# A change to a kernel

A Trainium2 kernel in Tile. Each change is traced through the code before it is run; then its result is given, and at the end why.

## The inputs

From the reference program:

~~~python
D_MODEL = 2048
BATCH = 1
SEQ = 256
DEPTH = 1
N_MIXERS = 3
HEAD_DIM = 64
N_HEADS = D_MODEL // HEAD_DIM
BRANCH = N_HEADS * HEAD_DIM
N_KV_A = N_HEADS // 8
KV_A = N_KV_A * HEAD_DIM
WINDOW = 128
BLOCK = 128
NORM_EPS = 1e-6
NEG = -1e30
A_COLS = BRANCH + 2 * KV_A + BRANCH
B_COLS = 4 * BRANCH
C_COLS = 4 * BRANCH + N_HEADS
CHUNK = 64
Q_BLOCK = 128
EPS = 1e-6
NEG_INF = -1e30
MLA_HEADS = 16
MLA_Q_RANK = 768
MLA_KV_RANK = 512
MLA_NOPE = 128
MLA_ROPE = 64
MLA_V = 128
MLA_QK = MLA_NOPE + MLA_ROPE
ROPE_THETA = 10000.0
DIFF_HEADS = 8
DIFF_HEAD_DIM = 128
DIFF_V = 2 * DIFF_HEAD_DIM
N_BRANCH = 2
MLA_MIX = MLA_HEADS * MLA_V
DIFF_MIX = DIFF_HEADS * DIFF_V
D_FF = -(-8 * D_MODEL // (3 * 256)) * 256
IN_SIZES = (MLA_Q_RANK, MLA_KV_RANK, MLA_ROPE,
            DIFF_HEADS * 2 * DIFF_HEAD_DIM, DIFF_HEADS * 2 * DIFF_HEAD_DIM, DIFF_MIX,
            N_BRANCH * D_MODEL)
D_IN = sum(IN_SIZES)
_drawn_inputs = setup_inputs
def setup_inputs(seed=0):
    out = dict(first_inputs(seed))
    for name, value in second_inputs(seed + 1).items():
        if name != "x":
            out[name + "_2"] = value
    return out
def setup_inputs(seed=0):
    import zlib
    import numpy as np
    out = dict(_drawn_inputs(seed))
    spreads = {}
    factors = {'g_post': 3.282,
     'attn_norm_g_2': 4.602,
     'b_gate_2': 25.136,
     'q_norm_g_2': 8.0,
     'kv_norm_g_2': 8.0,
     'lambda_k2_2': 7.221,
     'diff_norm_g_2': 28.549,
     'ffn_norm_g_2': 5.144,
     'final_norm_g_2': 7.875}
    for name, (base, spread) in spreads.items():
        noise = np.random.default_rng([zlib.crc32(name.encode()), seed]).standard_normal(out[name].shape)
        drawn = base * np.exp(spread * noise) if base else spread * noise
        out[name] = __import__('jax').numpy.asarray(drawn.astype(out[name].dtype))
    for name, factor in factors.items():
        out[name] = (out[name] * factor).astype(out[name].dtype)
    return out
~~~

## The kernel

This version passes the check below. Lines that stand in the diff are not repeated here, as marked.

~~~python
import math
from contextlib import ExitStack
import numpy as np
import concourse.bass as bass
import concourse.tile as tile
from concourse import mybir
from concourse._compat import with_exitstack
F32 = mybir.dt.float32
F32R = mybir.dt.float32r
AF = mybir.ActivationFunctionType
ALU = mybir.AluOpType
P = 128
S = 256
D = 2048
KD = D // P
DFF = 5632
KF = DFF // P
EPS = 1e-6
BIG = 3.0e38
CH = 16
HALF = 8
N_TILES = 5440
N_CHUNK = N_TILES // CH
G_PRE, G_POST, G_ATTN, G_Q, G_KV, G_FFN, B_GATE, G_DIFF, N_COLS = 0, 16, 32, 48, 54, 58, 74, 106, 108
C_ID, C_ROT, C_COS, C_SIN, C_DA, C_DM, C_DD, N_CST = 0, 128, 256, 512, 768, 1152, 1536, 1920
# ... lines 26 to 62 stand in the diff
        self.active = []
        self.count = 0
        self.ticks = 0
        self.every = 8
        self.apart = 2
    def add(self, work):
        self.queue.append(work)
    def tiles(self, n):
        self.count += n
        if self.count >= self.every:
            self.count = 0
            self.tick()
    def tick(self):
        self.ticks += 1
        for u in self.active:
            if self.ticks - u[1] >= self.apart:
                break
        else:
            if not self.queue:
                return
            u = [self.queue.pop(0), 0]
            self.active.append(u)
        u[1] = self.ticks
        if next(u[0], self) is self:
            self.active.remove(u)
    def drain(self):
        while self.queue or self.active:
            self.tick()
@with_exitstack
def block_kernel(ctx, tc, order, w, xt, cols, bc, fg, cst, out):
    nc = tc.nc
    const = ctx.enter_context(tc.tile_pool(name="const", bufs=1))
    up = ctx.enter_context(tc.tile_pool(name="units", bufs=1))
    raw = ctx.enter_context(tc.tile_pool(name="raw", bufs=3))
    split = ctx.enter_context(tc.tile_pool(name="split", bufs=4))
    small = ctx.enter_context(tc.tile_pool(name="small", bufs=1))
    psum = ctx.enter_context(tc.tile_pool(name="psum", bufs=1, space=bass.MemoryType.PSUM))
    W = Weights(tc, w, raw, split)
    between = Interleave()
    def unit(name, dt=F32):
        return up.tile([P, 512], dt, name=name, tag="u", bufs=NU)
    def sm(name, n=4):
# ... lines 105 to 129 stand in the diff
    nc.vector.memset(mhalf, -0.5)
    def gcol(base, i):
        return colt[:, base + i:base + i + 1]
# ... lines 133 to 144 stand in the diff
            self.i = 0
            self.acc = None
        def add(self, src):
            self.i += 1
            self.last = unit("sq")[:, 0:src.shape[-1]]
            nc.scalar.activation(out=self.last, in_=src, func=AF.Square)
            if self.acc is None:
                self.acc = self.last
            elif self.i < self.n:
                tt(self.acc, self.acc, self.last, ALU.add)
        def sums(self):
            ps = bank("t")
            ops = [(tb, p[:, o + tb * P:o + tb * P + P])
                   for p in (self.acc, self.last) for o in range(0, p.shape[-1], S) for tb in range(2)]
            for j, (tb, a) in enumerate(ops):
# ... lines 160 to 182 stand in the diff
        mm(ps[:, 0:S], lo, hl[:, 0:S], False, last)
        between.tiles(1)
    def gemm(name, m, acts):
        ps = bank("g")
        n = len(acts)
        for k in range(n):
            tile3(ps, name, k * P, m * P, acts[k], k == 0, k == n - 1)
        return ps
    def gemm4(name, ms, acts):
        pp = [bank("g"), bank("g"), bank("s"), bank("s")]
        n = len(acts)
        for k in range(n):
# ... lines 195 to 200 stand in the diff
        for j in range(4, n):
            yield j, gemm(name, m0 + j, acts)
    def nat3(o, hl, tb, hi, lo, first, last):
        xh = hl[:, tb * P:tb * P + P]
        xl = hl[:, S + tb * P:S + tb * P + P]
        mm(o, xh, hi, first, False)
        mm(o, xh, lo, False, False)
        mm(o, xl, hi, False, last)
    def gemm_nat(name, col, acts):
        pp = [bank("g") for _ in range(2)]
        n = len(acts)
        for k in range(n):
            hi, lo = W.take(name, k * P, col, 4)
            for tb in range(2):
                nat3(pp[tb], acts[k], tb, hi, lo, k == 0, k == n - 1)
            between.tiles(4)
        return pp
    def total(o, ps):
        nc.scalar.copy(out=o, in_=ps[:, S:])
        tt(o, o, ps[:, 0:S], ALU.add)
    def scaled(o, ps, rb):
        total(o, ps)
        tt(o, o, rb, ALU.mult)
    def scores(parts, ps):
        n = len(parts)
        for j, (q, k) in enumerate(parts):
            mm(ps[:, 0:P], q[:, 0:P], k[:, 0:P], j == 0, False)
        for j, (q, k) in enumerate(parts):
            mm(ps[:, P:384], q[:, P:S], k[:, 0:S], False, j == n - 1)
    def exps(ps, table, scale, negmax, sums, init):
        t = unit("prob")[:, 0:384]
        for qb, (a, b) in enumerate(((0, P), (P, 384))):
            nc.vector.tensor_tensor_reduce(out=t[:, a:b], in0=ps[:, a:b], in1=table[:, a:b], scale=-scale,
                                           scalar=init, op0=ALU.add, op1=ALU.min,
                                           accum_out=negmax[:, qb:qb + 1])
        for qb, (a, b) in enumerate(((0, P), (P, 384))):
# ... lines 237 to 258 stand in the diff
        for j in range(2):
            tile3(ps_k[j], "in_a", k * P, D + j * P, h[k], k == 0, k == KD - 1)
# ... lines 261 to 280 stand in the diff
        negmax, sums, t = sm("negmax"), sm("sums"), sm("tiny")
        p = []
        for e in range(2):
            ps = bank("s")
            rng = slice(64 * e, 64 * e + 64)
            scores([(q[rng], k_a[rng, kt * S:kt * S + S])], ps)
            slope = 2.0 ** (-8.0 * (heads[e] + 1) / 32)
            bias = unit("bias")[:, 0:384]
            nc.scalar.activation(out=bias, in_=tab_a, func=AF.Copy, scale=8.0 * slope)
            p.append(exps(ps, bias, 0.125, negmax[:, 2 * e:2 * e + 2], sums[:, 2 * e:2 * e + 2],
                          negsink[:, heads[e]:heads[e] + 1]))
        for e in range(2):
            nc.vector.tensor_scalar(out=t[:, 2 * e:2 * e + 2], in0=negmax[:, 2 * e:2 * e + 2],
                                    scalar1=sinks[:, heads[e]:heads[e] + 1], scalar2=None, op0=ALU.add)
        nc.scalar.activation(out=t, in_=t, func=AF.Exp)
        rec = sm("rec")
        tt(rec, t, sums, ALU.add)
        nc.vector.reciprocal(out=rec, in_=rec)
        for e in range(2):
            nc.scalar.activation(out=p[e][:, 0:P], in_=p[e][:, 0:P], func=AF.Copy, scale=rec[:, 2 * e:2 * e + 1])
# ... lines 301 to 307 stand in the diff
        for e in range(2):
            mm(ps[64 * e:64 * e + 64, 0:S], vs[2 * e], pts[e][:, 0:S], True, False)
# ... lines 310 to 325 stand in the diff
        nc.vector.scalar_tensor_tensor(out=z, in0=z, scalar=0.5, in1=half(o_a[j // 2], j), op0=ALU.mult, op1=ALU.mult)
        split_scaled(z, None, hl)
        g.append(hl)
    for j in range(16):
        ps = gemm("in_a", 20 + j, h)
        if j % 2 == 0:
            z2, th2 = unit("z"), unit("th")
        z, th = half(z2, j), half(th2, j)
# ... lines 334 to 363 stand in the diff
    rot_m = unit("rot_m")
# ... lines 365 to 390 stand in the diff
    def latent(banks, n, gbase, rb):
        sq = Squares(n)
        acts = []
        for m, ps in banks:
            t = unit("c")[:, 0:S]
            total(t, ps)
            sq.add(t)
            hl = unit(f"c{gbase}_{m}", F32R)
            split_scaled(t, gcol(gbase, m), hl)
            acts.append(hl)
        r = const.tile([P, 2], F32, name=f"lat_r{gbase}")
        def finish():
            tt(r, rstd(sq.sums(), n * P, r2sq), r_2, ALU.mult)
            rows(r, rb)
        return acts, r, finish
    def rotate(a):
        ps = bank("t")
        mm(ps[:, 0:S], rot, a, True, True)
        b = unit("rope_t")[:, 0:S]
# ... lines 410 to 429 stand in the diff
        negmax, sums, rec = sm("negmax"), sm("sums"), sm("rec")
        ps = bank("s")
        rng = slice(64 * (head % 2), 64 * (head % 2) + 64)
        scores([(qn, kn), (qr[rng], kr[rng])], ps)
        p = exps(ps, tab_m, scale_m, negmax, sums, BIG)
        nc.vector.reciprocal(out=rec[:, 0:2], in_=sums[:, 0:2])
        nc.scalar.activation(out=p[:, 0:P], in_=p[:, 0:P], func=AF.Copy, scale=rec[:, 0:1])
        nc.vector.tensor_scalar(out=p[:, P:384], in0=p[:, P:384], scalar1=rec[:, 1:2], scalar2=None, op0=ALU.mult)
        yield
        pt = transposed(p)
        yield
        ps = bank("t")
        mm(ps[:, 0:S], v[0], pt[:, 0:S], True, False)
# ... lines 443 to 457 stand in the diff
            ps = gemm("uk", 4 * u + i, ckv)
            if i % 2 == 0:
                kn.append(unit("k_n"))
            scaled(half(kn[-1], i), ps, rb_kv)
        pp = gemm_nat("uv", u * 512, ckv)
        v = []
        for tb in range(2):
            t = unit("v_m")
            nc.scalar.activation(out=t, in_=pp[tb], func=AF.Copy, scale=r_kv[:, tb:tb + 1])
# ... lines 467 to 473 stand in the diff
        between.add(rope_q(qr))
        qn = []
        for i in range(4):
            ps = gemm("uq", 4 * u + i, cq)
            if i % 2 == 0:
                qn.append(unit("q_n"))
            scaled(half(qn[-1], i), ps, rb_q)
            between.add(attend_m(4 * u + i, half(qn[-1], i), half(qr, i // 2), half(kn[i // 2], i),
                                 [t[:, i * P:i * P + P] for t in v]))
    y_d = [None] * 16
    scale_d = 1.0 / math.sqrt(128.0)
    g_d = const.tile([P, 2], F32, name="g_d")
    nc.vector.tensor_scalar(out=g_d, in0=colt[:, G_DIFF:G_DIFF + 2], scalar1=0.8, scalar2=None, op0=ALU.mult)
    tab_d = unit("tab_d")[:, 0:384]
    nc.scalar.dma_start(out=tab_d, in_=cst[:, C_DD:C_DD + 384])
    def attend_d(head, q, k, v):
        negmax, sums, rec = sm("negmax"), sm("sums"), sm("rec")
        slope = 2.0 ** -(head + 1)
        bias = unit("bias")[:, 0:384]
        nc.scalar.activation(out=bias, in_=tab_d, func=AF.Copy, scale=slope / scale_d)
        p = []
        for m in range(2):
            ps = bank("s")
            scores([(half(q, m), half(k, m))], ps)
            p.append(exps(ps, bias, scale_d, negmax[:, 2 * m:2 * m + 2], sums[:, 2 * m:2 * m + 2], BIG))
        nc.vector.reciprocal(out=rec, in_=sums)
        nc.vector.tensor_scalar(out=rec[:, 2:4], in0=rec[:, 2:4], scalar1=neglam, scalar2=None, op0=ALU.mult)
        for qb, (a, b) in enumerate(((0, P), (P, 384))):
            nc.scalar.activation(out=p[1][:, a:b], in_=p[1][:, a:b], func=AF.Copy, scale=rec[:, 2 + qb:3 + qb])
            nc.vector.scalar_tensor_tensor(out=p[0][:, a:b], in0=p[0][:, a:b], scalar=rec[:, qb:qb + 1],
                                           in1=p[1][:, a:b], op0=ALU.mult, op1=ALU.add)
        yield
        pt = transposed(p[0])
        yield
        ps = bank("t")
        mm(ps[:, 0:S], pt[:, 0:P], v[0], True, False)
        mm(ps[:, S:], pt[:, P:S], v[0], False, False)
        mm(ps[:, S:], pt[:, S:384], v[1], False, True)
        o = unit("o_d")
        ms = sm("ms_d", 2)
        for qb in range(2):
            nc.scalar.activation(out=half(o, qb), in_=half(ps, qb), func=AF.Square, accum_out=ms[:, qb:qb + 1])
        r = rstd(ms, S)
        for qb in range(2):
            nc.vector.tensor_scalar(out=half(o, qb), in0=half(ps, qb), scalar1=r[:, qb:qb + 1], scalar2=None,
                                    op0=ALU.mult)
        yield
        ps = bank("t")
        for dt in range(2):
            for qb in range(2):
                nc.tensor.transpose(out=ps[:, dt * S + qb * P:dt * S + qb * P + P],
                                    in_=o[:, qb * S + dt * P:qb * S + dt * P + P], identity=ident)
        for dt in range(2):
            y_d[2 * head + dt] = unit(f"y_d{2 * head + dt}", F32R)
            split_scaled(half(ps, dt), g_d[:, dt:dt + 1], y_d[2 * head + dt])
    hb = const.tile([P, 32], F32, name="hb")
    nc.vector.tensor_scalar(out=hb, in0=colt[:, B_GATE:B_GATE + 32], scalar1=0.5, scalar2=None, op0=ALU.mult)
    def gate(m, o):
        ps = gemm("gate", m, h)
        scaled(o, ps, rb_2)
        nc.scalar.activation(out=o, in_=o, func=AF.Tanh, scale=0.5, bias=hb[:, m:m + 1])
    mer = []
    for u in range(4):
        qk = []
        for c in (0, 16):
            for i in range(4):
                ps = gemm("dqk", c + 4 * u + i, h)
                if i % 2 == 0:
                    qk.append(unit("qk_d"))
                scaled(half(qk[-1], i), ps, rb_2)
        pp = gemm_nat("dv", u * 512, h)
        v = []
        for tb in range(2):
            t = unit("v_d")
            nc.scalar.activation(out=t, in_=pp[tb], func=AF.Copy, scale=r_2[:, tb:tb + 1])
            v.append(t)
        if u == 0:
            between.drain()
        for i in range(2):
            between.add(attend_d(2 * u + i, qk[i], qk[2 + i], [half(t, i) for t in v]))
        if u == 0:
            for m in range(16):
                if m % 2 == 0:
                    t2, m2 = unit("gate"), unit("m")
                gate(m, half(t2, m))
                ps = gemm("mla", m, y_m)
                t = half(m2, m)
                total(t, ps)
                nc.vector.scalar_tensor_tensor(out=t, in0=half(t2, m), scalar=1.0, in1=t, op0=ALU.add, op1=ALU.mult)
                mer.append(t)
    gates = []
    for m in range(16):
        if m % 2 == 0:
            t2 = unit("gate")
        gate(16 + m, half(t2, m))
        gates.append(half(t2, m))
    between.drain()
    mg = []
    for m in range(16):
        ps = gemm("diff", m, y_d)
        if m % 2 == 0:
            t2 = unit("md")
        t = half(t2, m)
        total(t, ps)
        nc.vector.scalar_tensor_tensor(out=t, in0=gates[m], scalar=1.0, in1=t, op0=ALU.add, op1=ALU.mult)
        tt(t, t, mer[m], ALU.add)
        hl = unit(f"mg{m}", F32R)
        nc.scalar.activation(out=hl[:, 0:S], in_=t, func=AF.Copy, scale=0.5)
        nc.vector.scalar_tensor_tensor(out=hl[:, S:], in0=t, scalar=0.5, in1=hl[:, 0:S].bitcast(F32),
                                       op0=ALU.mult, op1=ALU.subtract)
        mg.append(hl)
    sq = Squares(16)
    x2 = []
    h = []
    for m, ps in blocks("out", 0, 16, mg):
        t = x1[m]
        tt(t, t, ps[:, 0:S], ALU.add)
        tt(t, t, ps[:, S:], ALU.add)
        x2.append(t)
        hl = unit(f"h3_{m}", F32R)
        split_scaled(t, gcol(G_FFN, m), hl)
        h.append(hl)
        sq.add(t)
    rb = unit("rb_3")[:, 0:S]
# ... lines 598 to 603 stand in the diff
            for tb in range(2):
                yield
                ps = bank("t")
                for i in range(4):
                    nc.tensor.transpose(out=ps[:, i * P:i * P + P], in_=x2[4 * cb + i][:, tb * P:tb * P + P],
                                        identity=ident)
                t = unit("x2n")
                nc.scalar.copy(out=t, in_=ps)
                x2n.append(t)
    between.every, between.apart = 16, 1
    between.add(after_out())
    act = []
    for m in range(0, KF):
        if m == 0:
            b4 = gemm4("ffn", [0, KF, 1, KF + 1], h)
        t = unit("ffn")
        zg, zu = t[:, 0:S], t[:, S:]
        ps = b4[2 * m] if m < 2 else gemm("ffn", m, h)
        scaled(zg, ps, rb)
        nc.scalar.activation(out=zg, in_=zg, func=AF.Silu)
        ps = b4[2 * m + 1] if m < 2 else gemm("ffn", KF + m, h)
        total(zu, ps)
        tt(zu, zu, zg, ALU.mult)
        hl = unit(f"act{m}", F32R)
        split_scaled(zu, None, hl)
# ... lines 629 to 656 stand in the diff
def _constants():
    c = np.zeros((P, N_CST), np.float32)
    c[:, C_ID:C_ID + P] = np.eye(P)
    for b in (0, 64):
        for i in range(32):
            c[b + 32 + i, C_ROT + b + i] = -1.0
            c[b + i, C_ROT + b + 32 + i] = 1.0
    inv = np.float32(10000.0) ** (-np.arange(0, 64, 2, dtype=np.float32) / np.float32(64))
    ang = (np.arange(S, dtype=np.float32)[:, None] * inv[None, :]).astype(np.float32)
    for b in range(4):
        c[b * 32:b * 32 + 32, C_COS:C_COS + S] = np.cos(ang).T
        c[b * 32:b * 32 + 32, C_SIN:C_SIN + S] = np.sin(ang).T
    q = np.arange(P)[:, None]
    k = np.arange(S)[None, :]
    for q0, o, n in ((0, 0, P), (P, P, S)):
        qq, kk = q + q0, k[:, :n]
        dist = qq - kk
        c[:, C_DA + o:C_DA + o + n] = np.where((dist >= 0) & (dist < 128), -dist, -1e30)
        ok = kk // 64 <= qq // 64
        c[:, C_DM + o:C_DM + o + n] = np.where(ok, 0.0, -1e30)
        c[:, C_DD + o:C_DD + o + n] = np.where(ok, -np.abs(dist), -1e30)
    return c
def _columns(v):
    return np.asarray(v, np.float32).reshape(-1, P).T
def _matrices(i):
    pairs = []
    for j in range(16):
        kt = j // 8
        for hd in (16 * kt + j % 8, 16 * kt + 8 + j % 8):
            pairs.extend(range(hd * 64, hd * 64 + 64))
    pairs = np.array(pairs)
    in_a, in_2 = i["w_in_a"][0], i["w_in_2"][0]
    uq = i["w_uq_2"][0].reshape(768, 16, 192)
    ukv = i["w_ukv_2"][0].reshape(512, 16, 256)
    kpe = in_2[:, 1280:1344]
    ffn = np.concatenate([i["w_ffn_gate_2"][0], i["w_ffn_up_2"][0]], axis=1)
    return {
        "in_a": np.concatenate([in_a[:, :2048][:, pairs], in_a[:, 2048:2560], in_a[:, 2560:][:, pairs]], axis=1),
        "out_a": i["w_out_a"][0][pairs],
        "in_2": in_2[:, :1280],
        "kpe": np.concatenate([kpe, kpe], axis=1),
        "dqk": in_2[:, 1344:5440],
        "dv": in_2[:, 5440:7488],
        "gate": in_2[:, 7488:],
        "uq": np.concatenate([uq[:, :, :128].reshape(768, -1), uq[:, :, 128:].reshape(768, -1)], axis=1),
        "uk": ukv[:, :, :128].reshape(512, -1),
        "uv": ukv[:, :, 128:].reshape(512, -1),
        "mla": i["w_mla_proj_2"][0],
        "diff": i["w_diff_proj_2"][0],
        "out": i["w_out_2"][0],
        "ffn": ffn,
        "down": i["w_ffn_down_2"][0],
    }
def kernel(**inputs):
    import concourse.bacc as _bacc
    from concourse.bass_utils import run_bass_kernel_spmd as _run
    i = {k: np.asarray(v) for k, v in inputs.items() if 0 not in np.asarray(v).shape}
    nc = _bacc.Bacc("TRN2", target_bir_lowering=False, num_devices=1)
    arrays = {
        "xt": np.ascontiguousarray(i["x"][0].T.reshape(KD, P, S).transpose(1, 0, 2)),
        "cols": np.ascontiguousarray(np.concatenate([_columns(i[n]) for n in (
            "g_pre", "g_post", "attn_norm_g_2", "q_norm_g_2", "kv_norm_g_2", "ffn_norm_g_2", "b_gate_2",
            "diff_norm_g_2")], axis=1)),
        "bc": np.tile(np.concatenate([i[n].reshape(-1) for n in (
            "sinks_a", "lambda_q1_2", "lambda_q2_2", "lambda_k1_2", "lambda_k2_2")])[None], (P, 1)),
        "fg": np.tile(i["final_norm_g_2"].reshape(1, D), (P, 1)),
        "cst": _constants(),
    }
    shapes = {"w": (N_CHUNK, P, CH * P), **{n: a.shape for n, a in arrays.items()}}
    ap = {n: nc.dram_tensor(n, s, F32, kind="ExternalInput").ap() for n, s in shapes.items()}
    out = nc.dram_tensor("out", (S, D), F32, kind="ExternalOutput").ap()
    order = []
    with tile.TileContext(nc) as tc:
        block_kernel(tc, order, ap["w"], ap["xt"], ap["cols"], ap["bc"], ap["fg"], ap["cst"], out)
    assert len(order) <= N_CHUNK * CH, len(order)
    mats = _matrices(i)
    w = np.zeros((N_CHUNK, P, CH * P), np.float32)
    for n, (name, r, c) in enumerate(order):
        o = (n % CH) * P
        w[n // CH, :, o:o + P] = mats[name][r:r + P, c:c + P]
    arrays["w"] = w
    res = _run(nc, [arrays], core_ids=[0])
    return res.results[0]["out"].reshape(1, S, D)
~~~

## The check

Each version is built for the chip and then run in the instruction-level simulator with its race detector on. The run must end, and the outputs must be finite and agree with the reference within bounds. A version can fail by a data race, a semaphore race, a deadlock, NaN or inf, wrong values, a read of memory that it has not written, or a refusal by the build. The simulator fills memory that was never written with NaN and refuses most reads of bytes that still belong to an earlier tile. Tile gives a tile its slot at its first write; tiles of one tag take their slots in the order in which the code first writes them, while other ready work may be reordered; a deadlock over slots is found when the kernel is built.

## Change 1, to the kernel above

~~~diff
--- before.py
+++ after.py
@@ -26,37 +26,77 @@
 class Weights:
     def __init__(self, tc, w, raw, split):
         self.nc = tc.nc
+        self.tc = tc
         self.w = w
         self.raw = raw
         self.split = split
         self.order = []
         self.loaded = {}
-        self.step = None
-    def load(self, c, halves=(0, 1)):
+        self.halves = {}
+        self.pinned = ()
+        self.fine = 0
+    def load(self, c, first=0, n=CH):
         if c not in self.loaded:
             self.loaded[c] = self.raw.tile([P, CH * P], F32, name="w_raw", tag="w_raw", bufs=3)
         t = self.loaded[c]
-        a, b = halves[0] * HALF * P, (halves[-1] + 1) * HALF * P
+        a, b = first * P, (first + n) * P
         self.nc.sync.dma_start(out=t[:, a:b], in_=self.w[c][:, a:b])
+    def pin(self, after, until):
+        i = len(self.order)
+        self.pinned = range(i + after, i + until)
+    def cut(self, i, parts=None):
+        if i in self.halves:
+            return
+        nc = self.nc
+        c = i // CH
+        if c not in self.loaded:
+            self.load(c)
+        o = (i % CH) * P
+        src = self.loaded[c][:, o:o + HALF * P]
+        if o:
+            self.loaded.pop(c)
+        if parts is not None:
+            self.halves[i] = parts
+            for j, (hi, lo) in enumerate(parts):
+                q = slice(j * HALF * P // 2, (j + 1) * HALF * P // 2)
+                nc.scalar.copy(out=hi, in_=src[:, q])
+                nc.vector.tensor_tensor(out=lo, in0=src[:, q], in1=hi.bitcast(F32), op=ALU.subtract)
+            return
+        hi = self.split.tile([P, HALF * P], F32R, name="w_hi", tag="w_hi", bufs=4)
+        lo = self.split.tile([P, HALF * P], F32R, name="w_lo", tag="w_lo", bufs=4)
+        n_cut = 2 if i < self.fine else 1
+        for j in range(n_cut):
+            q = slice(j * HALF * P // n_cut, (j + 1) * HALF * P // n_cut)
+            a = nc.scalar.copy(out=hi[:, q], in_=src[:, q])
+            b = nc.vector.tensor_tensor(out=lo[:, q], in0=src[:, q], in1=hi.bitcast(F32)[:, q], op=ALU.subtract)
+            if i in self.pinned:
+                self.tc.keep_in_program_order(a)
+                self.tc.keep_in_program_order(b)
+        self.halves[i] = [(hi, lo)]
     def take(self, name, row, col, n=1):
-        nc = self.nc
         i = len(self.order)
-        if i % CH == 0:
-            if i // CH not in self.loaded:
-                self.load(i // CH)
-            self.cur = self.loaded.pop(i // CH)
         if i % HALF == 0:
-            o = (i % CH) * P
-            src = self.cur[:, o:o + HALF * P]
-            self.hi = self.split.tile([P, HALF * P], F32R, name="w_hi", tag="w_hi", bufs=4)
-            self.lo = self.split.tile([P, HALF * P], F32R, name="w_lo", tag="w_lo", bufs=4)
-            nc.scalar.copy(out=self.hi, in_=src)
-            nc.vector.tensor_tensor(out=self.lo, in0=src, in1=self.hi.bitcast(F32), op=ALU.subtract)
+            self.cut(i)
+            if i + HALF in self.pinned:
+                self.cut(i + HALF)
+            self.cur = self.halves.pop(i)
         assert i % HALF + n <= HALF
         for j in range(n):
             self.order.append((name, row, col + j * P))
-        o = (i % HALF) * P
-        return self.hi[:, o:o + n * P], self.lo[:, o:o + n * P]
+        per = HALF // len(self.cur)
+        o = (i % per) * P
+        return tuple(t[:, o:o + n * P] for t in self.cur[i % HALF // per])
+class Lazy:
+    def __init__(self, n, make):
+        self.n = n
+        self.make = make
+        self.made = []
+    def __len__(self):
+        return self.n
+    def __getitem__(self, k):
+        while len(self.made) < min(k + 2, self.n):
+            self.made.append(self.make(len(self.made)))
+        return self.made[k]
 class Interleave:
     def __init__(self):
         self.queue = []
@@ -105,25 +145,33 @@
         return small.tile([P, n], F32, name=name, tag="sm", bufs=16)
     def bank(tag):
         return psum.tile([P, 512], F32, name=f"ps_{tag}", tag=tag, bufs={"g": 4, "s": 2, "t": 2}[tag])
+    def half(t, i):
+        return t[:, (i % 2) * S:(i % 2) * S + S]
+    def pin(ins):
+        tc.keep_in_program_order(ins)
     def mm(o, a, b, start, stop):
         nc.tensor.matmul(out=o, lhsT=a, rhs=b, start=start, stop=stop, skip_group_check=True)
     def tt(o, a, b, op):
         nc.vector.tensor_tensor(out=o, in0=a, in1=b, op=op)
     colt = const.tile([P, N_COLS], F32, name="colt")
-    nc.scalar.dma_start(out=colt, in_=cols)
-    x_t = []
-    for i in range(8):
-        t = unit(f"x_t{i}")
-        nc.sync.dma_start(out=t.rearrange("p (a b) -> p a b", a=2), in_=xt[:, 2 * i:2 * i + 2, :])
-        x_t.append(t)
-        if i < 6:
-            W.load(i // 2, (i % 2,))
+    x_t = [unit(f"x_t{i}") for i in range(8)]
+    def load_x(k):
+        nc.sync.dma_start(out=half(x_t[k // 2], k), in_=xt[:, k, :])
+    load_x(0)
+    nc.sync.dma_start(out=colt, in_=cols)
+    W.load(0, 0, 4)
+    load_x(1)
+    W.load(0, 4, 4)
+    for k in range(2, 16, 2):
+        nc.sync.dma_start(out=x_t[k // 2].rearrange("p (a b) -> p a b", a=2), in_=xt[:, k:k + 2, :])
+        if k < 12:
+            W.load(k // 4, 8 * (k // 2 % 2), 8)
     ident = const.tile([P, P], F32, name="ident")
-    nc.scalar.dma_start(out=ident, in_=cst[:, C_ID:C_ID + P])
+    nc.gpsimd.dma_start(out=ident, in_=cst[:, C_ID:C_ID + P])
     sinks = const.tile([P, 32], F32, name="sinks")
-    nc.scalar.dma_start(out=sinks, in_=bc[:, 0:32])
+    nc.gpsimd.dma_start(out=sinks, in_=bc[:, 0:32])
     tab_a = unit("tab_a")[:, 0:384]
-    nc.scalar.dma_start(out=tab_a, in_=cst[:, C_DA:C_DA + 384])
+    nc.gpsimd.dma_start(out=tab_a, in_=cst[:, C_DA:C_DA + 384])
     ones = const.tile([P, P], F32, name="ones")
     nc.vector.memset(ones, 1.0)
     mhalf = const.tile([P, 2], F32, name="mhalf")
@@ -133,12 +181,13 @@
     def split_scaled(src, g, hl):
         hi = hl[:, 0:S]
         if g is None:
-            nc.scalar.copy(out=hi, in_=src)
-            tt(hl[:, S:], src, hi.bitcast(F32), ALU.subtract)
+            a = nc.scalar.copy(out=hi, in_=src)
+            b = nc.vector.tensor_tensor(out=hl[:, S:], in0=src, in1=hi.bitcast(F32), op=ALU.subtract)
         else:
-            nc.scalar.activation(out=hi, in_=src, func=AF.Copy, scale=g)
-            nc.vector.scalar_tensor_tensor(out=hl[:, S:], in0=src, scalar=g, in1=hi.bitcast(F32),
-                                           op0=ALU.mult, op1=ALU.subtract)
+            a = nc.scalar.activation(out=hi, in_=src, func=AF.Copy, scale=g)
+            b = nc.vector.scalar_tensor_tensor(out=hl[:, S:], in0=src, scalar=g, in1=hi.bitcast(F32),
+                                               op0=ALU.mult, op1=ALU.subtract)
+        return a, b
     class Squares:
         def __init__(self, n):
             self.n = n
@@ -160,23 +209,26 @@
                 mm(ps[:, tb:tb + 1], a, ones[:, 0:1], j == 0, j == len(ops) - 1)
             return ps[:, 0:2]
     def rstd(src, dim, scale=None):
-        t = sm("ms", 2)
+        n = src.shape[-1]
+        t = sm("ms", n)
         if scale is None:
             nc.vector.tensor_scalar(out=t, in0=src, scalar1=1.0 / dim, scalar2=EPS, op0=ALU.mult, op1=ALU.add)
         else:
             nc.vector.scalar_tensor_tensor(out=t, in0=src, scalar=1.0 / dim, in1=scale, op0=ALU.mult, op1=ALU.mult)
             nc.vector.tensor_scalar(out=t, in0=t, scalar1=EPS, scalar2=None, op0=ALU.add)
-        r = sm("rstd", 2)
-        nc.gpsimd.tensor_tensor(out=r, in0=t, in1=mhalf, op=ALU.pow)
+        r = sm("rstd", n)
+        nc.gpsimd.tensor_tensor(out=r, in0=t, in1=mhalf[:, 0:n], op=ALU.pow)
         return r
-    def rows(r, rb):
+    def rows(r, rb=None):
         dg = unit("diag")[:, 0:S]
         for tb in range(2):
             nc.vector.tensor_scalar(out=dg[:, tb * P:tb * P + P], in0=ident, scalar1=r[:, tb:tb + 1], scalar2=None,
                                     op0=ALU.mult)
         ps = bank("t")
         mm(ps[:, 0:S], ones, dg, True, True)
-        nc.vector.tensor_copy(out=rb, in_=ps[:, 0:S])
+        if rb is not None:
+            nc.vector.tensor_copy(out=rb, in_=ps[:, 0:S])
+        return ps[:, 0:S]
     def tile3(ps, name, row, col, hl, first, last):
         hi, lo = W.take(name, row, col)
         mm(ps, hi, hl, first, False)
@@ -195,6 +247,16 @@
             for j, m in enumerate(ms):
                 tile3(pp[j], name, k * P, m * P, acts[k], k == 0, k == n - 1)
         return pp
+    def gemm_sum(name, m, acts):
+        ps = bank("g")
+        n = len(acts)
+        for k in range(n):
+            hi, lo = W.take(name, k * P, m * P)
+            mm(ps[:, 0:S], hi, acts[k][:, 0:S], k == 0, False)
+            mm(ps[:, 0:S], hi, acts[k][:, S:], False, False)
+            mm(ps[:, 0:S], lo, acts[k][:, 0:S], False, k == n - 1)
+            between.tiles(1)
+        return ps
     def blocks(name, m0, n, acts):
         for j, ps in enumerate(gemm4(name, range(m0, m0 + 4), acts)):
             yield j, ps
@@ -237,22 +299,25 @@
             nc.scalar.activation(out=t[:, a:b], in_=t[:, a:b], func=AF.Exp, scale=-1.0, bias=negmax[:, qb:qb + 1],
                                  accum_out=sums[:, qb:qb + 1])
         return t
-    def transposed(p):
+    def transposed(p, on_act=False):
         ps = bank("t")
         for j in range(3):
             nc.tensor.transpose(out=ps[:, j * P:j * P + P], in_=p[:, j * P:j * P + P], identity=ident)
         pt = unit("prob_t")[:, 0:384]
-        nc.vector.tensor_copy(out=pt, in_=ps[:, 0:384])
+        if on_act:
+            nc.scalar.copy(out=pt, in_=ps[:, 0:384])
+        else:
+            nc.vector.tensor_copy(out=pt, in_=ps[:, 0:384])
         return pt
-    def half(t, i):
-        return t[:, (i % 2) * S:(i % 2) * S + S]
     sq = Squares(8)
-    h = []
-    for i in range(8):
-        for j in range(2):
-            hl = unit(f"h{2 * i + j}", F32R)
-            split_scaled(half(x_t[i], j), gcol(G_PRE, 2 * i + j), hl)
-            h.append(hl)
+    def first_h(k):
+        hl = unit(f"h{k}", F32R)
+        for ins in split_scaled(half(x_t[k // 2], k), gcol(G_PRE, k), hl):
+            pin(ins)
+        return hl
+    h = Lazy(KD, first_h)
+    W.pin(0, 64)
+    W.fine = 16
     ps_k = [bank("g"), bank("g")]
     ps_v = bank("s")
     for k in range(KD):
@@ -261,20 +326,25 @@
         hi, lo = W.take("in_a", k * P, D + 256, 2)
         for tb in range(2):
             nat3(half(ps_v, tb), h[k], tb, hi, lo, k == 0 and tb == 0, k == KD - 1 and tb == 1)
-    for i in range(8):
-        sq.add(x_t[i])
-    r_a = rstd(sq.sums(), D)
-    rbs = unit("rb_a")
-    rb = rbs[:, 0:S]
-    rows(r_a, rb)
+    r_a = const.tile([P, 2], F32, name="r_a")
+    rb = unit("rb_a")[:, 0:S]
     negsink = const.tile([P, 32], F32, name="negsink")
-    nc.vector.tensor_scalar(out=negsink, in0=sinks, scalar1=-1.0, scalar2=None, op0=ALU.mult)
     k_a = unit("k_a")
-    for j in range(2):
-        scaled(half(k_a, j), ps_k[j], rb)
     v_a = unit("v_a")
-    for tb in range(2):
-        nc.scalar.activation(out=half(v_a, tb), in_=half(ps_v, tb), func=AF.Copy, scale=r_a[:, tb:tb + 1])
+    def first_norm():
+        for i in range(8):
+            sq.add(x_t[i])
+            if i % 2:
+                yield
+        nc.vector.tensor_copy(out=r_a, in_=rstd(sq.sums(), D))
+        yield
+        rows(r_a, rb)
+        yield
+        for j in range(2):
+            scaled(half(k_a, j), ps_k[j], rb)
+        for tb in range(2):
+            nc.scalar.activation(out=half(v_a, tb), in_=half(ps_v, tb), func=AF.Copy, scale=r_a[:, tb:tb + 1])
+        nc.vector.tensor_scalar(out=negsink, in0=sinks, scalar1=-1.0, scalar2=None, op0=ALU.mult)
     def attend_a(j, q, o):
         kt = j // 8
         heads = (16 * kt + j % 8, 16 * kt + 8 + j % 8)
@@ -301,7 +371,7 @@
             nc.vector.tensor_scalar(out=p[e][:, P:384], in0=p[e][:, P:384], scalar1=rec[:, 2 * e + 1:2 * e + 2],
                                     scalar2=None, op0=ALU.mult)
         yield
-        pts = [transposed(p[e]) for e in range(2)]
+        pts = [transposed(p[e], e == 1) for e in range(2)]
         yield
         ps = bank("t")
         vs = [v_a[:, tb * S + (2 * kt + e) * 64:tb * S + (2 * kt + e) * 64 + 64] for e in range(2) for tb in range(2)]
@@ -310,16 +380,31 @@
         for e in range(2):
             mm(ps[64 * e:64 * e + 64, P:S], vs[2 * e + 1], pts[e][:, S:384], False, True)
         nc.scalar.copy(out=o, in_=ps[:, 0:S])
-    between.every, between.apart = 8, 2
+        done.add(j)
+    done = set()
+    between.every, between.apart = 2, 1
+    between.add(first_norm())
     o_a = []
     for j in range(16):
         ps = gemm("in_a", j, h)
+        if j == 0:
+            between.drain()
+            between.every, between.apart = 9, 2
         if j % 2 == 0:
             q, o = unit("q_a"), unit("o_a")
             o_a.append(o)
         scaled(half(q, j), ps, rb)
         between.add(attend_a(j, half(q, j), half(o, j)))
-    z_a = []
+    lam = unit("lam")
+    nc.gpsimd.dma_start(out=lam, in_=bc[:, 32:544])
+    tt(lam[:, 0:S], lam[:, 0:S], lam[:, S:], ALU.mult)
+    dots = sm("dots", 2)
+    nc.vector.tensor_reduce(out=dots, in_=lam[:, 0:S].rearrange("p (a b) -> p a b", a=2), op=ALU.add,
+                            axis=mybir.AxisListType.X)
+    nc.scalar.activation(out=dots, in_=dots, func=AF.Exp)
+    neglam = const.tile([P, 1], F32, name="neglam")
+    tt(neglam, dots[:, 1:2], dots[:, 0:1], ALU.subtract)
+    nc.vector.tensor_scalar(out=neglam, in0=neglam, scalar1=0.2, scalar2=None, op0=ALU.subtract)
     g = []
     def gate_a(j, z):
         hl = unit(f"g{j}", F32R)
@@ -334,30 +419,43 @@
         scaled(z, ps, rb)
         nc.scalar.activation(out=th, in_=z, func=AF.Tanh, scale=0.5)
         nc.vector.scalar_tensor_tensor(out=z, in0=th, scalar=1.0, in1=z, op0=ALU.add, op1=ALU.mult)
+        while j not in done:
+            between.tick()
         gate_a(j, z)
     between.drain()
     y = []
     sq = Squares(16)
-    for m, ps in blocks("out_a", 0, 16, g):
-        if m % 2 == 0:
-            y2 = unit("y")
-        t = half(y2, m)
+    y2 = [unit("y") for _ in range(8)]
+    for m, ps in blocks("out_a", 0, 15, g):
+        t = half(y2[m // 2], m)
         total(t, ps)
         sq.add(t)
         nc.scalar.activation(out=t, in_=t, func=AF.Copy, scale=gcol(G_POST, m))
         y.append(t)
-    rb = unit("rb_y")[:, 0:S]
-    rows(rstd(sq.sums(), D), rb)
-    h = []
+    n_next = len(W.order) + KD
+    for i in range(0, 64, HALF):
+        W.cut(n_next + i, None if i < 32 else [(unit("w_hi_u", F32R), unit("w_lo_u", F32R)) for _ in range(2)])
+    ps = gemm_sum("out_a", 15, g)
+    sq.add(ps[:, 0:S])
+    rb = rows(rstd(sq.sums(), D))
+    t = half(y2[7], 1)
+    nc.scalar.activation(out=t, in_=ps[:, 0:S], func=AF.Copy, scale=gcol(G_POST, 15))
+    y.append(t)
     x1 = []
-    for k in range(KD):
-        t = y[k]
-        tt(t, t, rb, ALU.mult)
-        tt(t, t, half(x_t[k // 2], k), ALU.add)
-        x1.append(t)
+    def residual_1(k):
+        if k == len(x1) and k < KD:
+            t = y[k]
+            pin(nc.vector.tensor_tensor(out=t, in0=t, in1=rb, op=ALU.mult))
+            pin(nc.vector.tensor_tensor(out=t, in0=t, in1=half(x_t[k // 2], k), op=ALU.add))
+            x1.append(t)
+    def second_h(k):
+        residual_1(k)
+        residual_1(k + 1)
         hl = unit(f"h2_{k}", F32R)
-        split_scaled(t, gcol(G_ATTN, k), hl)
-        h.append(hl)
+        for ins in split_scaled(x1[k], gcol(G_ATTN, k), hl):
+            pin(ins)
+        return hl
+    h = Lazy(KD, second_h)
     rope = unit("rope")
     nc.scalar.dma_start(out=rope, in_=cst[:, C_COS:C_COS + 512])
     cos, sin = rope[:, 0:S], rope[:, S:]
@@ -365,26 +463,15 @@
     rot, tab_m = rot_m[:, 384:512], rot_m[:, 0:384]
     nc.scalar.dma_start(out=rot, in_=cst[:, C_ROT:C_ROT + P])
     nc.scalar.dma_start(out=tab_m, in_=cst[:, C_DM:C_DM + 384])
-    lam = unit("lam")
-    nc.scalar.dma_start(out=lam, in_=bc[:, 32:544])
-    tt(lam[:, 0:S], lam[:, 0:S], lam[:, S:], ALU.mult)
-    dots = sm("dots", 2)
-    nc.vector.tensor_reduce(out=dots, in_=lam[:, 0:S].rearrange("p (a b) -> p a b", a=2), op=ALU.add,
-                            axis=mybir.AxisListType.X)
-    nc.scalar.activation(out=dots, in_=dots, func=AF.Exp)
-    neglam = const.tile([P, 1], F32, name="neglam")
-    tt(neglam, dots[:, 1:2], dots[:, 0:1], ALU.subtract)
-    nc.vector.tensor_scalar(out=neglam, in0=neglam, scalar1=0.2, scalar2=None, op0=ALU.subtract)
     r_2 = const.tile([P, 2], F32, name="r_2")
     r2sq = const.tile([P, 2], F32, name="r2sq")
     rb2_kr = unit("rb2_kr")
     rb_2, kr = rb2_kr[:, 0:S], rb2_kr[:, S:]
     rb_lat = unit("rb_lat")
     rb_kv, rb_q = rb_lat[:, 0:S], rb_lat[:, S:]
+    sq_2 = Squares(16)
     def norm_2():
-        sq = Squares(16)
-        for t in x1:
-            sq.add(t)
+        sq = sq_2
         nc.vector.tensor_copy(out=r_2, in_=rstd(sq.sums(), D))
         tt(r2sq, r_2, r_2, ALU.mult)
         rows(r_2, rb_2)
@@ -410,20 +497,32 @@
         tt(b, ps[:, 0:S], sin, ALU.mult)
         tt(a, a, cos, ALU.mult)
         tt(a, a, b, ALU.add)
+    def fin(f):
+        yield
+        yield
+        f()
     between.every, between.apart = 5, 3
     ckv, r_kv, fin_kv = latent(blocks("in_2", 6, 4, h), 4, G_KV, rb_kv)
-    def norms():
+    ps = gemm("kpe", 0, h)
+    def norms(ps):
+        for i, t in enumerate(x1):
+            sq_2.add(t)
+            if i % 4 == 3:
+                yield
+        for _ in range(5):
+            yield
         norm_2()
         yield
+        scaled(kr, ps, rb_2)
         fin_kv()
-    between.add(norms())
-    ps = gemm("kpe", 0, h)
-    def k_rope(ps):
-        scaled(kr, ps, rb_2)
+        yield
         yield
         rotate(kr)
-    between.add(k_rope(ps))
+    between.add(norms(ps))
+    between.apart = 1
     cq, r_q, fin_q = latent(((m, gemm("in_2", m, h)) for m in range(6)), 6, G_Q, rb_q)
+    between.drain()
+    between.add(fin(fin_q))
     y_m = [None] * 16
     scale_m = 1.0 / math.sqrt(192.0)
     def attend_m(head, qn, qr, kn, v):
@@ -443,15 +542,10 @@
         mm(ps[:, P:S], v[1], pt[:, S:384], False, True)
         y_m[head] = unit(f"y_m{head}", F32R)
         split_scaled(ps[:, 0:S], None, y_m[head])
-    def fin(f):
-        f()
-        return
-        yield
     def rope_q(qr):
+        yield
         for i in range(2):
             rotate(half(qr, i))
-        return
-        yield
     for u in range(4):
         kn = []
         for i in range(4):
@@ -467,7 +561,7 @@
             v.append(t)
         if u == 0:
             between.drain()
-            fin_q()
+            between.apart = 3
         qr = unit("q_r")
         for i in range(2):
             scaled(half(qr, i), gemm("uq", 16 + 2 * u + i, cq), rb_q)
@@ -598,6 +692,7 @@
     r_3 = const.tile([P, 2], F32, name="r_3")
     x2n = []
     def after_out():
+        yield
         nc.vector.tensor_copy(out=r_3, in_=rstd(sq.sums(), D))
         rows(r_3, rb)
         for cb in range(4):
@@ -629,28 +724,45 @@
         act.append(hl)
     between.drain()
     tot = sm("tot", 8)
-    xo = []
+    fgt = []
     for cb in range(4):
-        pp = gemm_nat("down", cb * 512, act)
-        fgt = unit("fgt")
-        nc.scalar.dma_start(out=fgt, in_=fg[:, cb * 512:cb * 512 + 512])
-        for tb in range(2):
+        t = unit("fgt")
+        nc.gpsimd.dma_start(out=t, in_=fg[:, cb * 512:cb * 512 + 512])
+        fgt.append(t)
+    def residual(cb, tb, ps):
+        t = x2n[2 * cb + tb]
+        nc.vector.scalar_tensor_tensor(out=t, in0=ps, scalar=r_3[:, tb:tb + 1], in1=t, op0=ALU.mult, op1=ALU.add)
+        nc.scalar.activation(out=unit("sqn"), in_=t, func=AF.Square, accum_out=tot[:, 4 * tb + cb:4 * tb + cb + 1])
+    for cb in range(3):
+        for tb, ps in enumerate(gemm_nat("down", cb * 512, act)):
+            residual(cb, tb, ps)
             t = x2n[2 * cb + tb]
-            nc.vector.scalar_tensor_tensor(out=t, in0=pp[tb], scalar=r_3[:, tb:tb + 1], in1=t, op0=ALU.mult,
-                                           op1=ALU.add)
-            s = unit("sqn")
-            nc.scalar.activation(out=s, in_=t, func=AF.Square, accum_out=tot[:, 4 * tb + cb:4 * tb + cb + 1])
-            tt(t, t, fgt, ALU.mult)
-    ms = sm("ms_f", 2)
-    nc.vector.tensor_reduce(out=ms, in_=tot.rearrange("p (a b) -> p a b", a=2), op=ALU.add, axis=mybir.AxisListType.X)
-    r = rstd(ms, D)
-    for cb in range(4):
-        for tb in range(2):
+            tt(t, t, fgt[cb], ALU.mult)
+    pp = [bank("g") for _ in range(2)]
+    n_held = 4 * HALF // 4
+    held = []
+    for k in range(KF):
+        hi, lo = W.take("down", k * P, 3 * 512, 4)
+        if k < KF - n_held:
+            for tb in range(2):
+                nat3(pp[tb], act[k], tb, hi, lo, k == 0, False)
+        else:
+            held.append((k, hi, lo))
+    for tb in range(2):
+        for k, hi, lo in held:
+            nat3(pp[tb], act[k], tb, hi, lo, False, k == KF - 1)
+        residual(3, tb, pp[tb])
+        ms = sm("ms_f", 1)
+        nc.vector.tensor_reduce(out=ms, in_=tot[:, 4 * tb:4 * tb + 4], op=ALU.add, axis=mybir.AxisListType.X)
+        r = rstd(ms, D)
+        for cb in range(4):
             t = x2n[2 * cb + tb]
-            if tb:
-                nc.vector.tensor_scalar(out=t, in0=t, scalar1=r[:, tb:tb + 1], scalar2=None, op0=ALU.mult)
+            if cb == 3:
+                nc.vector.scalar_tensor_tensor(out=t, in0=t, scalar=r, in1=fgt[cb], op0=ALU.mult, op1=ALU.mult)
+            elif cb == 1:
+                nc.vector.tensor_scalar(out=t, in0=t, scalar1=r, scalar2=None, op0=ALU.mult)
             else:
-                nc.scalar.activation(out=t, in_=t, func=AF.Copy, scale=r[:, tb:tb + 1])
+                nc.scalar.activation(out=t, in_=t, func=AF.Copy, scale=r)
             nc.sync.dma_start(out=out[tb * P:tb * P + P, cb * 512:cb * 512 + 512], in_=t)
     order.extend(W.order)
 NU = 71
~~~

### Trace

1. Hunks in order.
- `Weights`: `load` by tile ranges (tag `w_raw`, 3 slots); new `pin`, `cut` (tags `w_hi`, `w_lo`, 4 slots each, or caller-supplied `parts`); `take` uses `self.halves`; new `Lazy`.
- Prologue: `x_t` and weights in finer DMAs; `colt` now on the sync queue; `ident`, `sinks`, `tab_a` moved to the gpsimd queue.
- `split_scaled` returns its instructions; `rstd` takes a width of 1 or 2; `rows` returns its PSUM bank, and its copy into `rb` is optional.
- `gemm_sum`: one "g" bank, columns 0:256, three matmuls per k.
- `transposed(on_act)`; `half` moved up; `h` becomes `Lazy`; `first_norm` deferred.
- `done` set; `lam` block moved earlier.
- `out_a`: 15 blocks, eight cuts ahead into `w_hi`/`w_lo` and 16 units, then `gemm_sum` for block 15; lazy residual and `h2`.
- Latents, `norms`, `fin`, `rope_q` reordered.
- `after_out` yields first; the tail holds the last "down" weights.

2. Prologue. `load_x(0)` and `load_x(1)` fill both halves of `x_t[0]`; the loop at k = 2, 4, ..., 14 fills `x_t[1]` to `x_t[7]`. Chunk 0 gets tiles 0:4 and 4:8, then k = 2 gives `W.load(0, 8, 8)`. k = 4 and 6 fill chunk 1, k = 8 and 10 chunk 2. That is three chunks in three raw slots, fully written. The moved DMAs write SBUF from DRAM without a cast, which the gpsimd queue can do. Closed.

3. First weights. Does the look-ahead overrun `w_hi`? `W.pin(0, 64)` makes `pinned` range(0, 64). `take` at i = 0 cuts 0 and 8; at i = 8 it cuts 16 while 8 is in use. The last trip, i = 56, tests 64, which is outside. At most two pending cuts need only earlier slots, whose matmuls come earlier in the code. `fine = 16` splits cuts 0 and 8 into two copies, which together cover 1024 columns. `h[k]` makes h up to k + 1, from x tiles and `colt` only. Closed.

4. `first_norm` and `h`. The k/v loop leaves `ps_k` in two "g" banks and `ps_v` in an "s" bank. The generator needs bank "t" for `sums` and `rows`, then evacuates them. During j = 0 `gemm` takes a third "g" bank; `drain` runs before `scaled(half(q, j), ps, rb)`. So `rb`, `k_a`, `v_a` and `negsink` are written before a first read. Nothing in the generator needs a slot that only later work frees. Closed.

5. `done`. Does `while j not in done: between.tick()` end? All 16 `attend_a` are queued before the gate loop, every tick either advances one or counts up `ticks` towards `apart`, and each ends with `done.add(j)`. It ends.

6. Weight index at `out_a`. Each k of the first loop takes two single tiles and one pair: 16 × 4 = 64. The q loop takes 16 × 16 = 256, giving 320; the gate loop takes 256, giving 576. `blocks("out_a", 0, 15, g)` takes four columns by `gemm4` and eleven by `gemm`: 15 × 16 = 240, giving 816. Hence `n_next = len(W.order) + KD` = 816 + 16 = 832. Both are multiples of 16, so cuts align.

7. The cuts ahead. `for i in range(0, 64, HALF)` runs i = 0, 8, 16, 24, 32, 40, 48, 56. `None if i < 32` sends 832, 840, 848 and 856 to `self.split.tile(... tag="w_hi", bufs=4)`; 864 to 888 go to units, two pairs each, 4 × 4 = 16 units. Raw chunks 52 to 55 are each popped at their second half, so three raw slots rotate as the copies finish.

Are the units enough? About x_t 8, g 16, y 8 and these 16 make 48, plus a few singles, against 71. That closes without trouble.

8. What happens to `w_hi` next? The line after the loop is `ps = gemm_sum("out_a", 15, g)`. Its first `take` has i = 816, and `i % HALF == 0` calls `self.cut(816)`. Was 816 cut already? `pinned` is still range(0, 64), and the only other `cut` calls were for 832 and up, so 816 is not in `self.halves`. The call has `parts` None and writes a fifth `w_hi` after 832 to 856, and a fifth `w_lo`.

In code order the four tiles 832, 840, 848, 856 are first written before tile 816. Older tiles, up to 808, free their slots as block 14's matmuls finish, and those slots go to 832 to 856. The pool has four slots per tag, so 816 must wait until 832 is released.

9. When is 832 released? Its readers are the matmuls of `blocks("in_2", 6, 4, h)`, the first takes after index 832. They need `h[0]`, made by `second_h(0)`, which calls `residual_1(0)`: `in0=t, in1=rb`. `rb = rows(rstd(sq.sums(), D))` needs `sq.add(ps[:, 0:S])`, a read of the bank that `gemm_sum` fills. `gemm_sum`'s first matmul, `mm(ps[:, 0:S], hi, ...)`, reads the `hi` of cut 816.

So 816 waits for 832's slot, and 832's release waits, through `h[0]`, `rb` and `ps`, for 816. Can reordering escape? First writes within one tag keep code order, so 816 cannot go before 832. The other three tiles, 840 to 856, are also read only by `in_2` matmuls on `h`. No fifth slot exists, since `bufs=4` stands in both the pool and the tile call. The cycle closes on every schedule.

10. PSUM operands in the same stretch. `rb` is a PSUM view in tag "t", read as the only PSUM input of a VectorE multiply whose other input is SBUF; the Trainium skill's PSUM page allows one PSUM tensor input. `sq.add(ps[:, 0:S])` is a ScalarE read of PSUM, which is allowed. `gemm_sum` starts with `k == 0` once in its own bank. No fault.

11. The tail, for comparison. `n_held` = 8, so k = 36 to 43 are held. At four tiles per k that is four cuts, exactly four slots, and no later cut follows. k = 36 stands at tile 144 of the column, a cut boundary. The matmuls for `tb` 0 and 1 need nothing else. Had a cut come behind them, it would have stuck as in step 8; here none does. `fgt` and `tot` are written before they are read, and `rstd(ms, D)` with n = 1 reads `mhalf[:, 0:1]`.

12. Deferred latent work: `norms` uses x1, complete after the first `in_2` pass because `Lazy` reaches k = 15, and `fin(fin_q)` is drained at u = 0 before `rb_q` is used. No fault.

13. Weighing. The slot cycle of steps 8 and 9 is certain and is met when the build allocates slots, before any value is computed. No earlier fault appears in the printed lines. The forecast is a deadlock over the `w_hi`/`w_lo` slots, found at the build.

Verdict before the run: it deadlocks (chance of passing: 3 in 100).

### Result

The version deadlocked.

~~~text
DeadlockException: Deadlock detected!
Tile w_hi_3643 (needed by I-3645, InstTensorCopy from kernel.py::70) is waiting for a slot of tag 'w_hi' (without tag= or offset=, a tile's tag is its name) of pool 'split' (bufs=4); all of that tag's slots are held by w_hi_3586, w_hi_3590, w_hi_3596, w_hi_3600.
Tile w_raw_4113 (needed by I-4114, InstDMACopy from kernel.py::43) is waiting for a slot of tag 'w_raw' (without tag= or offset=, a tile's tag is its name) of pool 'raw' (bufs=3); all of that tag's slots are held by w_raw_3641, w_raw_3973, w_raw_4016.
If the tiles on a line above must be live at the same time, raise bufs= for their tag or give some of them another tag.
  line 841, in kernel: with tile.TileContext(nc) as tc:
~~~

## Trying a fix

Steps 8 and 9 found it: `w_hi_3643` is cut 816, and `w_hi_3586`, `w_hi_3590`, `w_hi_3596`, `w_hi_3600` are cuts 832 to 856. `w_raw_4113` queues behind `w_raw_3641`, which that cut reads. Here cuts 816 and 824 are to precede the look-ahead, so it moves behind `gemm_sum`.

~~~diff
--- before.py
+++ after.py
@@ -433,8 +433,8 @@
         nc.scalar.activation(out=t, in_=t, func=AF.Copy, scale=gcol(G_POST, m))
         y.append(t)
-    n_next = len(W.order) + KD
+    ps = gemm_sum("out_a", 15, g)
+    n_next = len(W.order)
     for i in range(0, 64, HALF):
         W.cut(n_next + i, None if i < 32 else [(unit("w_hi_u", F32R), unit("w_lo_u", F32R)) for _ in range(2)])
-    ps = gemm_sum("out_a", 15, g)
     sq.add(ps[:, 0:S])
     rb = rows(rstd(sq.sums(), D))
~~~

Cuts 816 and 824 now come first, and their matmuls need only `g`, so their slots pass on to 848 and 856. `n_next` stays 832. The four column pass of `in_2` takes exactly 832 to 895, so cut 896 waits only for matmuls that need no later cut. Units stay near 48 of 71. The main risk is a fault in the reordered latent work or the tail that the build never reached. Chance of passing: 87 in 100.

The patched version gave wrong values.

~~~text
output 0 (1, 256, 2048): relative error 2.069e-01 (under 2e-2 is asked for); farthest at (0, 154, 1012): -5.618937969207764 for 3.9806203842163086
~~~

### A second try, on top of the first

The first fault is gone: the build ends and the run gives numbers, so another fault that it hid now shows, and the trace did not name it. The change puts a `yield` before the rotations in `rope_q`. `tick` resumes an active item only when `apart` ticks have passed, here 3, and otherwise starts the next queued one. `rope_q(qr)` starts within the first `uq` gemm, six tiles against `every` = 5. One tick later `attend_m(4 * u, ...)` may start, and its first stretch calls `scores` on `qr[rng]` before `rotate(half(qr, i))` is in the code. Tile orders the read before the rotation, so no race shows; the scores use unrotated queries. A repair must rotate before any `attend_m` starts. Dropping the leading `yield` does so, since the queue is first in, first out.

~~~diff
--- before.py
+++ after.py
@@ -544,7 +544,8 @@
         split_scaled(ps[:, 0:S], None, y_m[head])
     def rope_q(qr):
-        yield
         for i in range(2):
             rotate(half(qr, i))
+        return
+        yield
     for u in range(4):
         kn = []
~~~

With no leading `yield`, `rope_q` emits both rotations in the tick that starts it, ahead of every `attend_m` queued behind it. The other deferred items are safe as read: `first_norm`, `norms` and `fin(fin_q)` are drained before their results are used, and `after_out` writes `rb` within the four ticks of `gemm4`. No slot or bank is added. What remains is a further value fault in lines not printed or misread. Chance of passing: 92 in 100.

The patched version passed the check.

The pass confirms both patches together: slots no longer cycle, and queries are rotated before they are read; nothing was run on a chip. Each cures its fault. Given up are, in code order, the cuts ahead of block 15's matmuls and the gap before `rotate`. "`rope_q(qr)` starts within the first `uq` gemm" is sure only for u = 0, since later units may find older work queued. "A repair must rotate before any `attend_m` starts" is too strict: the rotation of a `qr` must come ahead of only the four `attend_m` that read it. No other place needs mending.

## Why change 1 failed

Two rules decide the case. The stated check gives the first: tiles of one tag are first written in code order, so with `bufs=4` a fifth cannot pass four whose readers wait for it. Before the change, `take` cut each group only when its first tile was used, so no later group held a slot ahead of it.

The second comes from `Interleave.tick`. The queue orders only the starts of its items, while, with `apart` above 1, a `yield` lets the next item start before the first resumes. Tile keeps the order in which conflicting reads and writes of the same bytes are traced, so a rotation traced after `scores` comes too late. Before the change, `rope_q` rotated in its first stretch, and each `attend_m` queued behind it could start only afterwards.

On a chip. The build stops while the instructions are being ordered, so no program exists and nothing reaches a chip.

The trace in hindsight. The forecast of a deadlock was right, by the real cause: step 8 found the fifth `w_hi`, step 9 closed the cycle.

Step 8 is false in "the only other `cut` calls were for 832 and up": `take` itself had cut every eighth index from 0 to 808. Its conclusion about 816 stands.

Step 11 is false in "it would have stuck as in step 8": the held matmuls need no later cut, so a cut behind them would only wait until they free a slot.

Step 12 never tested `rope_q`, so its "No fault" does not hold. The first try's run gave wrong values, and the patched version, with the leading `yield` gone, passed. Step 13 weighed only the fault that the build meets first.

To carry over. When a change fills a rotating tag ahead of use, count every first write to that tag between the early fill and its readers. If those readers depend on a later tile of the same tag and the slots are all taken, the build cannot order them. When it adds a `yield` to queued work, check that nothing queued behind it can read, before it resumes, what is now written after the `yield`.
